# A change to a kernel

A Trainium2 kernel in raw Bass. Each change is traced through the code before it is run; then its result is given, and at the end why.

## The inputs

From the reference program:

~~~python
D_MODEL = 1024
BATCH = 1
SEQ = 256
DEPTH = 2
EPS = 1e-6
N_MEM = 256
MLSTM_HEADS = 4
MLSTM_DH = 128
MLSTM_W = MLSTM_HEADS * MLSTM_DH
MLSTM_CHUNK = 128
CONV_W = 4
M_INIT = -1e30
DIL_PATTERNS = ((128, 1), (512, 4), (2048, 16))
DIL_HEADS_PER_GROUP = 4
DIL_DH = 64
DIL_W = 3 * DIL_HEADS_PER_GROUP * DIL_DH
DIL_OUT_W = DIL_HEADS_PER_GROUP * DIL_DH
Q_BLOCK = 128
MEM_HEADS = 4
MEM_DH = 128
MEM_W = MEM_HEADS * MEM_DH
N_BRANCH = 3
IN_SPLITS = (MLSTM_W, MLSTM_W, MLSTM_W, MLSTM_W, 2 * MLSTM_HEADS, DIL_W, DIL_W, DIL_W, MEM_W, N_BRANCH * D_MODEL)
IN_COLS = 4 * MLSTM_W + 2 * MLSTM_HEADS + 3 * DIL_W + MEM_W + N_BRANCH * D_MODEL
D_FF = 11 * D_MODEL // 4
N_EXPERTS = 8
TOP_K = 2
D_FF_EXPERT = 7 * D_MODEL // 2
MOE_TOKEN_BLOCK = 128
N_DENSE = (DEPTH + 1) // 2
N_MOE = DEPTH // 2
kernel_name = 'hybrid_mlstm_dilated_memory_moe'
_drawn_inputs = setup_inputs
def setup_inputs(seed: int = 0) -> dict:
    key = jax.random.key(seed)
    ks = jax.random.split(key, 24)
    def nrm(k, shape, scale):
        return jax.random.normal(k, shape, jnp.float32) * scale
    def gain(k, shape):
        return 1.0 + 0.02 * jax.random.normal(k, shape, jnp.float32)
    b_i = nrm(ks[4], (DEPTH, MLSTM_HEADS), 0.1)
    b_f = 3.0 + nrm(ks[5], (DEPTH, MLSTM_HEADS), 0.5)
    return {
        'x': nrm(ks[0], (BATCH, SEQ, D_MODEL), 1.0),
        'mem': nrm(ks[1], (BATCH, N_MEM, D_MODEL), 1.0),
        'norm_mix': gain(ks[2], (DEPTH, D_MODEL)),
        'w_in': nrm(ks[3], (DEPTH, D_MODEL, IN_COLS), D_MODEL ** -0.5),
        'conv_qk': nrm(ks[6], (DEPTH, CONV_W, 2 * MLSTM_W), CONV_W ** -0.5),
        'b_gate_if': jnp.concatenate([b_i, b_f], axis=-1),
        'mlstm_norm': gain(ks[7], (DEPTH, MLSTM_W)),
        'norm_mem': gain(ks[8], (DEPTH, D_MODEL)),
        'w_mem_kv': nrm(ks[9], (DEPTH, D_MODEL, 2 * MEM_W), D_MODEL ** -0.5),
        'w_br_m': nrm(ks[10], (DEPTH, MLSTM_W, D_MODEL), MLSTM_W ** -0.5),
        'w_br_d': nrm(ks[11], (DEPTH, DIL_OUT_W, D_MODEL), DIL_OUT_W ** -0.5),
        'w_br_x': nrm(ks[12], (DEPTH, MEM_W, D_MODEL), MEM_W ** -0.5),
        'w_out': nrm(ks[13], (DEPTH, D_MODEL, D_MODEL), D_MODEL ** -0.5),
        'norm_ffn': gain(ks[14], (DEPTH, D_MODEL)),
        'ffn_w_gate': nrm(ks[15], (N_DENSE, D_MODEL, D_FF), D_MODEL ** -0.5),
        'ffn_w_up': nrm(ks[16], (N_DENSE, D_MODEL, D_FF), D_MODEL ** -0.5),
        'ffn_w_down': nrm(ks[17], (N_DENSE, D_FF, D_MODEL), D_FF ** -0.5),
        'moe_router': nrm(ks[18], (N_MOE, D_MODEL, N_EXPERTS), D_MODEL ** -0.5),
        'moe_w_gate': nrm(ks[19], (N_MOE, N_EXPERTS, D_MODEL, D_FF_EXPERT), D_MODEL ** -0.5),
        'moe_w_up': nrm(ks[20], (N_MOE, N_EXPERTS, D_MODEL, D_FF_EXPERT), D_MODEL ** -0.5),
        'moe_w_down': nrm(ks[21], (N_MOE, N_EXPERTS, D_FF_EXPERT, D_MODEL), D_FF_EXPERT ** -0.5),
        'norm_final': gain(ks[22], (D_MODEL,)),
    }
def setup_inputs(seed=0):
    import zlib
    import numpy as np
    out = dict(_drawn_inputs(seed))
    spreads = {}
    factors = {'mlstm_norm': 14.449, 'norm_mem': 8.0, 'norm_final': 7.981, 'norm_ffn': 4.315}
    for name, (base, spread) in spreads.items():
        noise = np.random.default_rng([zlib.crc32(name.encode()), seed]).standard_normal(out[name].shape)
        drawn = base * np.exp(spread * noise) if base else spread * noise
        out[name] = __import__('jax').numpy.asarray(drawn.astype(out[name].dtype))
    for name, factor in factors.items():
        out[name] = (out[name] * factor).astype(out[name].dtype)
    return out
~~~

## The kernel

This version passes the check below. Parts that the changes do not touch are left out, as marked.

~~~python
import concourse.bass as bass
from concourse import mybir
from contextlib import ExitStack
def hybrid_trunk(nc: bass.Bass, x_in, mem_in, norm_mix, w_in, conv_qk, b_gate_if, mlstm_norm, norm_mem,
                 w_mem_kv, w_br_m, w_br_d, w_br_x, w_out, norm_ffn, ffn_w_gate, ffn_w_up, ffn_w_down,
                 moe_router, moe_w_gate, moe_w_up, moe_w_down, norm_final, out):
    f32, f32r, i32 = mybir.dt.float32, mybir.dt.float32r, mybir.dt.int32
    ALU, ACT, AX = mybir.AluOpType, mybir.ActivationFunctionType, mybir.AxisListType
    P = 128
    S, D = x_in.shape[1], x_in.shape[2]
    L = w_in.shape[0]
    TT, KT = S // P, D // P
    NM = mem_in.shape[1]
    MH, MD = 4, 128
    MW = MH * MD
    XH, XD = 4, 128
    XW = XH * XD
    DG, DHG, DD = 3, 4, 64
    DW = DG * DHG * DD
    E = moe_router.shape[2]
# ... lines 21 to 27 stand in the diff
    C_VD = C_QD + 2 * DW
    C_QX = C_VD + DW
    C_G = C_QX + XW
    CH = 2048
    UC = CH // KT
    RAW, HI = 5, 4
    MRAW, MHI = 7, 7
    AHEAD, MAHEAD = 3, 3
    HC = 512
    def rows(w, k0, nk, c0, nc_):
        return w[k0 * P:(k0 + nk) * P, c0:c0 + nc_].rearrange("(t p) n -> p t n", p=P)
    chunks = []
# ... lines 40 to 45 left out
    def mixer_plan(l):
        mem = w_mem_kv[l]
        units = [(i * UC, "F", ("km", i)) for i in range(XW // UC)] + [(XW + i * UC, "T", ("vm", i)) for i in range(XW // UC)]
        for i, (c0, form, to) in enumerate(units):
# ... lines 50 to 56 left out
        def add(kind, c0, width, form):
# ... lines 58 to 86 left out
        for s, (c0, n, form, to) in enumerate(units):
            plan.append(("unit", dict(c=chunk(w, 0, KT, c0, n), form=form, to=to, l=l, ex=extras.pop(s, []), src="x")))
        assert not extras
        for pos, (b, wb, kt) in enumerate(((1, w_br_d[l], DHG * DD // P), (0, w_br_m[l], MW // P), (2, w_br_x[l], XW // P))):
# ... lines 91 to 120 left out
    NJ = FE // HC
# ... lines 122 to 127 left out
    EC = len(moe_chunks)
    assert EC % MRAW == 0 and EC % MHI == 0
    ctx = ExitStack()
    with ctx:
        base = (nc.sbuf_base + 31) // 32 * 32
        top = [base]
        def at(name, shape, dt=f32, off=None):
            size = 4
            for n in shape[1:]:
                size *= n
            if off is None:
                off = top[0]
                top[0] += (size + 31) // 32 * 32
            return nc.alloc_sbuf_tensor_at(name, shape, dt, offset=off)
        raw = [at(f"raw{i}", [P, CH]) for i in range(RAW)]
        lo = [at(f"w_lo{i}", [P, CH], f32r, off=base + i * CH * 4) for i in range(RAW)]
        hi = [at(f"w_hi{i}", [P, CH], f32r) for i in range(HI)]
# ... lines 145 to 149 left out
        xn = at("x_normed", [P, TT, D])
# ... lines 151 to 193 left out
        junk = at("junk", [P, TT, D], off=f0)
        sg = at("silu_g", [P, 2, HC], off=f0)
        hh = at("hidden", [P, 2, HC], off=f0 + 4096)
# ... lines 197 to 200 left out
        yhi = at("y_hi", [P, D], f32r, off=r1 + 8192)
        ylo = at("y_lo", [P, D], f32r, off=r1 + 12288)
# ... lines 203 to 209 left out
        ident = at("ident", [P, P])
        identr = at("ident_r", [P, P], f32r)
        ones = at("ones", [P, P])
# ... lines 213 to 218 left out
        NCW, NROWS = L * 4 * 8, L * 4 * 8 + 3 * L * KT
        cwn = at("channel_rows", [NROWS, P], off=r1 + 2048)
# ... lines 221 to 225 left out
        ss = at("mean_sq_halves", [P, TT, 2])
        var = at("var", [P, TT])
# ... lines 228 to 233 stand in the diff
        ef = at("exp_f", [P, TT, MH])
# ... lines 235 to 253 left out
        lg = at("logits", [P, TT, E])
# ... lines 255 to 271 left out
        gs = at("slot_gate", [P, 1])
        flag = at("overflow", [P, 1], i32)
        assert top[0] <= nc.sbuf_usable_end, (top[0], nc.sbuf_usable_end)
        ps = nc.alloc_psum_tensor("ps", [P, 8, HC], f32)
# ... lines 276 to 279 left out
        hi_done, lo_done, chunk_used = sem("hi_done"), sem("lo_done"), sem("chunk_used")
        ident_made, bif_loaded = sem("ident_made"), sem("gate_bias_loaded")
        consts_loaded, consts_made, masks_made = sem("consts_loaded"), sem("consts_made"), sem("masks_made")
        cw_psum, cw_ready = sem("conv_w_psum"), sem("conv_w_ready")
# ... lines 284 to 286 left out
        rstd_ready, normed = sem("rstd_diag_ready"), sem("normed")
        tr_psum, tr_hi, tr_lo = sem("transposed"), sem("transposed_hi"), sem("transposed_lo")
        unit_done, unit_act, unit_dve = sem("unit_done"), sem("unit_read_act"), sem("unit_read_dve")
# ... lines 290 to 306 left out
        m_pick, m_gath, m_xehi, m_xelo, m_putp, m_put, m_y, m_scat, m_added = (sem("moe_" + n) for n in ("pick", "gathered", "xe_hi", "xe_lo", "put_psum", "put", "y", "scattered", "added"))
        squares, m_squares = sem("mean_squares"), sem("moe_mean_squares")
        xn_hi, xn_lo = sem("x_normed_hi"), sem("x_normed_lo")
        m_gsp = sem("moe_slot_gate_parts")
        m_yhi, m_gs = sem("moe_y_hi"), sem("moe_slot_gate")
        out_stored = sem("out_stored")
        gunits = []
        for kind, a in plan:
# ... lines 315 to 326 left out
        for kind, a in plan:
# ... lines 328 to 342 left out
        for kind, a in plan:
# ... lines 344 to 354 left out
        def view(t, n, kt):
            return t[:, 0:n * kt].rearrange("p (k n) -> p k n", k=kt)
        new, n_rstd, seen = {}, {}, 0
        for kind, a in plan:
# ... lines 359 to 361 left out
            elif kind == "xt":
                new[a["src"]] = a["tr"]
# ... lines 364 to 369 stand in the diff
        HT_ORDER = [4, 2, 3, 0, 1]
# ... lines 371 to 380 left out
        def evac(l, kind, i=None):
# ... lines 382 to 393 left out
        def _(eng):
# ... lines 395 to 408 left out
            def experts(r):
                with eng.Fori(0, E) as e:
                    for k, (kind, j, part) in enumerate(moe_chunks):
                        eng.wait_ge(chunk_used, e * EC + (NDC + r * E * EC + k - MRAW + 1))
                        w = {"g": moe_w_gate, "u": moe_w_up, "d": moe_w_down}[kind][0][bass.ds(e, 1)]
                        if kind == "d":
                            k0 = 4 * j + 2 * part
                            src = w[:, k0 * P:(k0 + 2) * P, 0:D]
                            dst = view(raw_moe[k % MRAW], D, 2)
                        else:
                            src = w[:, 4 * part * P:4 * (part + 1) * P, j * HC:(j + 1) * HC]
                            dst = view(raw_moe[k % MRAW], HC, 4)
                        eng.dma_start(dst, src.rearrange("e (t p) n -> p (e t) n", p=P))\
                           .then_inc(moe_loaded[k % MRAW], 16)
            experts(0)
            eng.wait_ge(flag_ready, 1)
# ... lines 425 to 434 stand in the diff
            def link(ins):
                n[0] += 1
                ins.then_inc(pool_seq, 1)
                eng.wait_ge(pool_seq, n[0])
# ... lines 439 to 474 left out
            eng.wait_ge(tr_psum, tr_ht[L - 1][4] + 1)
# ... lines 476 to 482 stand in the diff
                eng.tensor_tensor(xnlo[:, t, :], xn[:, t, :], xnhi[:, t, :].bitcast(f32), ALU.subtract).then_inc(xn_lo, 1)
# ... lines 484 to 486 left out
        def _(eng):
            n = [0]
            def link(ins):
                n[0] += 1
                ins.then_inc(act_seq, 1)
                eng.wait_ge(act_seq, n[0])
            def act(dst, src, func=ACT.Copy, **kw):
                return eng.activation(dst, src, func, **kw)
            def split_hi(c):
# ... lines 496 to 498 left out
                kt, n_ = chunks[c][1:]
# ... lines 500 to 505 stand in the diff
                eng.wait_ge(chunk_used, e * EC + (NDC + r * E * EC + m - MHI + 1))
                act(hi_moe[m % MHI][:, :], raw_moe[m % MRAW][:, :]).then_inc(hi_done, 1)
            def mean_square(scratch, t, h):
                cols = slice(h * HC, (h + 1) * HC)
                return act(scratch[:, t, cols], x[:, t, cols], ACT.Square, scale=D ** -0.5, accum_out=ss[:, t, h:h + 1])
            def transposed_hi(tr, bank, dst):
                eng.wait_ge(tr_psum, tr + 1)
                act(dst, ps[:, bank, :]).then_inc(tr_hi, 1)
            def xt(a):
                dst = mthi if a["src"] == "mem" else xthi
# ... lines 516 to 522 left out
            def unit(a):
                (kind, i), l, u = a["to"], a["l"], a["u"]
                eng.wait_ge(*product[u])
                src = ps[:, u % 2, :]
                fm2 = src.rearrange("p (f s) -> p f s", f=2)
                cols = slice(i * UC, (i + 1) * UC)
                if kind in ("km", "qx", "qd", "kd"):
                    dst = {"km": kmT, "qx": qx, "qd": qd, "kd": kd}[kind]
                    act(dst[:, 2 * i:2 * i + 2, :], fm2).then_inc(unit_act, 1)
                elif kind in ("vm", "vd"):
                    act({"vm": vm, "vd": vd}[kind][:, :, cols], fm2).then_inc(unit_act, 1)
                elif kind == "vml":
                    act(vaug[:, :, 2 * i:2 * i + 2, 0:MD],
                        src.rearrange("p (t h d) -> p t h d", t=TT, h=2)).then_inc(unit_act, 1)
                elif kind in ("qm", "km2"):
# ... lines 538 to 540 left out
                    act(convx[:, ci % 2, :, 3:3 + S], fm2).then_inc(unit_act, 1)
                elif kind == "om":
                    act(so[:, :, cols], fm2, ACT.Tanh, scale=0.5).then_inc(unit_act, 1)
                elif kind == "g":
# ... lines 545 to 552 stand in the diff
                    act(ef[:, :, :], ef[:, :, :], ACT.Ln, bias=1.0).then_inc(if_ln, 1)
                if kind == "route":
# ... lines 555 to 561 stand in the diff
            def extra(name, k, l, a):
                pt = slots_mem * l + k + (XH if name[0] == "d" else 0)
                mix = mixes * l + k + {"m": 0, "d": XH + MH}.get(name[0], 0)
# ... lines 565 to 629 left out
            def hidden_hi(r, e, j):
                eng.wait_ge(m_tp, e * NJ + (r * E * NJ + j + 1))
                act(hThi[:, j % 2, :], ps[:, 4 + j % 2, :]).then_inc(m_thi, 1)
# ... lines 633 to 636 left out
            def experts(r):
                for m in range(0 if r else AHEAD, MAHEAD):
                    split_hi_moe(r, 0, m)
                gathered_hi(r, 0)
                with eng.Fori(0, E) as e:
                    act(warm[:, :], ident[:, 0:1], ACT.Silu)
                    for k, (kind, j, part) in enumerate(moe_chunks):
                        if kind == "g" and part == 1:
                            eng.wait_ge(chunk_used, e * EC + (NDC + r * E * EC + k + 1))
                            if j >= 2:
                                eng.wait_ge(m_hid, e * NJ + (r * E * NJ + j - 1))
                            act(sg[:, j % 2, :], ps[:, 2 * (j % 2), :], ACT.Silu).then_inc(m_silu, 1)
                            if j:
                                hidden_hi(r, e, j - 1)
# ... lines 651 to 658 stand in the diff
                            split_hi_moe(r, e, k + MAHEAD)
                        else:
                            with eng.If(e < E - 1):
# ... lines 662 to 690 stand in the diff
            XT = (xthi, xtlo)
            def weights(c):
                kt, n_ = chunks[c][1:]
                return view(hi[c % HI], n_, kt), view(lo[c % RAW], n_, kt)
# ... lines 695 to 701 stand in the diff
                if first and k % 2 == 0 and a.get("fresh") is not None:
                    eng.wait_ge(tr_lo, a["fresh"] + k // 2 + 1)
            def unit(a):
                c, u, l = a["c"], a["u"], a["l"]
                kt, n_ = chunks[c][1:]
                w = weights(c)
                wait_bank(eng, u)
                xT = (mthi, mtlo) if a["src"] == "mem" else XT
                if a["form"] == "F":
                    for f in range(n_ // P):
                        for k in range(kt):
# ... lines 713 to 718 stand in the diff
                            xt_part(a, t == 0, k)
                            last = mm3(ps[:, u % 2, t * n_:(t + 1) * n_], parts(xT, slice(None), k, slice(t * P, (t + 1) * P)),
                                       parts(w, slice(None), k), k == 0, k == kt - 1)
                last.then_inc(chunk_used, 1)
# ... lines 723 to 729 stand in the diff
                    eng.wait_ge(unit_act, evac(l, "qx"))
                    if k >= 2:
                        eng.wait_ge(p_mem, XH * l + k - 1)
                    for t in range(TT):
                        last = mm(ps[:, 2 + k % 2, t * NM:(t + 1) * NM], [(qx[:, k, t * P:(t + 1) * P], kmT[:, k, :])])
                    last.then_inc(s_mem, 1)
                elif name == "memC":
                    eng.wait_ge(p_mem, XH * l + k + 1)
                    if pt:
# ... lines 739 to 745 stand in the diff
                    if mix:
# ... lines 747 to 757 left out
                elif name in ("brow", "mrow"):
                    n_ = 2 * l + (name == "mrow")
# ... lines 760 to 780 left out
                elif name in ("dS", "dR"):
# ... lines 782 to 789 left out
                    for g in ((0, 1) if name == "dS" else (2,)):
                        q_, k_ = qd[o:o + DD, 2 * g + tile, :], kd[o:o + DD, 2 * g + tile, :]
                        mm(ps[:, 2 + g % 2, 0:P], [(q_[:, 0:P], k_[:, 0:P])])
                        mm(ps[:, 2 + g % 2, P:3 * P], [(q_[:, P:S], k_)]).then_inc(s_d, 1)
                elif name == "dT":
                    eng.wait_ge(p_d, DHG * l + k + 1)
                    eng.wait_ge(pt_ready, pt)
                    if not k:
# ... lines 798 to 804 stand in the diff
                    eng.wait_ge(pt_ready, pt + 1)
# ... lines 806 to 811 left out
                elif name == "ht":
                    src, ks, _, _ = ht_src(k)
# ... lines 814 to 820 left out
                        eng.wait_ge(mix_read, mixes * (l + 1))
# ... lines 822 to 830 stand in the diff
                    keep_warm(16)
                eng.wait_ge(rstd_ready, a["rstd"])
                if a["src"] == "mem":
# ... lines 834 to 841 left out
                    eng.wait_ge(y_read, 4)
# ... lines 843 to 858 stand in the diff
                elif kind == "merged":
# ... lines 860 to 866 left out
                eng.wait_ge(lo_done, c + 1)
# ... lines 868 to 921 left out
            mm(ps[:, 7, 2 * E:3 * E], [(ones[:, :], sel[:, 0, :]), (ones[:, :], sel[:, 1, :])]).then_inc(route_pos, 1)
            def gather(r, e, first=False):
# ... lines 924 to 926 left out
                if first:
                    eng.wait_ge(xn_lo, TT)
                for k in range(KT):
                    last = mm(ps[:, 2 + k // 4, (k % 4) * P:(k % 4 + 1) * P],
# ... lines 931 to 940 stand in the diff
                        .then_inc(m_scat, 1)
# ... lines 942 to 958 stand in the diff
            def expert_chunk(r, e, k):
                kind, j, part = moe_chunks[k]
                eng.wait_ge(lo_done, e * EC + (NDC + r * E * EC + k + 1))
                if kind == "d":
                    w = view(hi_moe[k % MHI], D, 2), view(lo_moe[k % MRAW], D, 2)
                    if part == 0:
                        eng.wait_ge(m_tlo, e * NJ + (r * E * NJ + j + 1))
# ... lines 966 to 985 left out
                elif kind == "g":
# ... lines 987 to 991 left out
                    else:
                        eng.wait_ge(m_tlo, e * NJ + (r * E * NJ + j - 2))
                    hidden_T(r, e, j - 1)
                elif j == 1:
                    eng.wait_ge(m_added, e * 4 + (r * (E + 1) * 4 + 4))
# ... lines 997 to 1005 stand in the diff
        def _(eng):
            n = [0]
            def link(ins):
                n[0] += 1
                ins.then_inc(dve_seq, 1)
                eng.wait_ge(dve_seq, n[0])
            tt, ts, stt = eng.tensor_tensor, eng.tensor_scalar, eng.scalar_tensor_tensor
            def split_lo(c):
                if c >= NDC:
                    split_lo_moe(0, 0, c - NDC)
# ... lines 1016 to 1021 stand in the diff
                eng.wait_ge(hi_done, e * EC + (NDC + r * E * EC + m + 1))
                tt(lo_moe[m % MRAW][:, :], raw_moe[m % MRAW][:, :], hi_moe[m % MHI][:, :].bitcast(f32), ALU.subtract)\
                    .then_inc(lo_done, 1)
            def transposed_lo(tr, bank, dst, hi_):
                eng.wait_ge(tr_hi, tr + 1)
                tt(dst, ps[:, bank, :], hi_.bitcast(f32), ALU.subtract).then_inc(tr_lo, 1)
# ... lines 1028 to 1034 left out
            def mean_square(src, t, h):
                cols = slice(h * HC, (h + 1) * HC)
                return eng.tensor_tensor_reduce(xn[:, t, cols], src[:, t, cols], src[:, t, cols], 1.0 / D, 0.0,
                                                ALU.mult, ALU.add, ss[:, t, h:h + 1])
# ... lines 1039 to 1041 left out
            def stats(n_):
                src, rd = (mem, rdm) if n_ == 0 else (x, rdx)
# ... lines 1044 to 1058 left out
            def xt(a):
                hi_, lo_ = (mthi, mtlo) if a["src"] == "mem" else (xthi, xtlo)
                for q in range(KT // 2):
                    eng.wait_ge(tr_hi, a["tr"] + q + 1)
                    for i in range(2):
                        k = 2 * q + i
                        last = stt(lo_[:, k, :], ps[:, 4 + q, i * S:(i + 1) * S], gain_col(a["n"], k), hi_[:, k, :].bitcast(f32),
                                   ALU.mult, ALU.subtract)
                    last.then_inc(tr_lo, 1)
# ... lines 1068 to 1074 stand in the diff
                    for f in range(2):
                        y = convy[:, ci % 2, f * S:(f + 1) * S]
                        xx = convx[:, ci % 2, f, j:j + S]
# ... lines 1078 to 1090 left out
            def unit(a):
                (kind, i), l, u = a["to"], a["l"], a["u"]
                cols = slice(i * UC, (i + 1) * UC)
                if kind == "om":
                    eng.wait_ge(unit_act, read_count(u))
                    link(ts(so[:, :, cols], so[:, :, cols], 0.5, 0.5, ALU.mult, ALU.add))
                elif kind == "g":
                    eng.wait_ge(unit_act, read_count(u))
                    v = gates[:, i // 4, :, (i % 4) * UC:(i % 4 + 1) * UC]
                    ts(v, v, 0.5, 0.5, ALU.mult, ALU.add).then_inc(gate_done, 1)
                elif kind == "if":
                    eng.wait_ge(unit_act, read_count(u))
# ... lines 1103 to 1108 stand in the diff
                    eng.wait_ge(if_ln, l + 1)
                    stt(lf[:, :, :], f_, 0.0, ef[:, :, :], ALU.min, ALU.subtract).then_inc(logf, 1)
                elif kind == "route":
                    route(u)
                for name, k in a["ex"]:
                    extra(name, k, l, a)
            def extra(name, k, l, a):
# ... lines 1116 to 1122 left out
                elif name in ("memE", "dE"):
                    eng.wait_ge(mix_psum, mix + 1)
                    link(eng.reciprocal(rec[:, :], den[:, k % 2, :]))
                    dst, w_ = (hx, XD) if name == "memE" else (hd, DD)
# ... lines 1127 to 1190 left out
                elif name in ("dS", "dR"):
                    eng.wait_ge(consts_made, 2)
                    for g in ((0, 1) if name == "dS" else (2,)):
                        eng.wait_ge(s_d, DG * (DHG * l + k) + g + 1)
                        tt(probs[:, k % 2, g, :], ps[:, 2 + g % 2, 0:3 * P], dmask[:, g, :], ALU.add).then_inc(d_masked, 1)
                    if name == "dR":
# ... lines 1197 to 1199 left out
                        ts(nb[:, k % 2, :], mx[:, k % 2, :], -(DD ** -0.5), None, ALU.mult).then_inc(max_d, 1)
                elif name == "ht":
                    _, _, dst, k0 = ht_src(k)
# ... lines 1203 to 1208 stand in the diff
                    own = lg[:, t, :].unsqueeze(2).broadcast_to([P, E, E])
                    tt(gt[:, :, :], others, own, ALU.is_gt)
                    link(tt(eq[:, :, :], others, own, ALU.is_equal))
                    link(tt(eq[:, :, :], eq[:, :, :], lt[:, :, :], ALU.mult))
                    link(tt(gt[:, :, :], gt[:, :, :], eq[:, :, :], ALU.add))
# ... lines 1214 to 1231 left out
            for kind, a in plan:
# ... lines 1233 to 1283 left out
                elif kind == "outproj" and a["q"] == 1:
                    for t in range(TT):
                        u = a["u"] + t
                        eng.wait_ge(*product[u])
                        cols = slice(a["h"] * HC, (a["h"] + 1) * HC)
# ... lines 1289 to 1298 left out
                elif kind == "ffn_end":
                    eng.wait_ge(chunk_used, chunk_of["down", NP_ - 1] + 1)
                    for t in range(TT):
                        for h in range(2):
                            cols = slice(h * HC, (h + 1) * HC)
# ... lines 1304 to 1312 left out
            def gathered_lo(r, e):
                eng.wait_ge(m_xehi, e + (r * E + 1))
                tt(xelo[:, :, :].rearrange("p k s -> p (k s)"), ps[:, 2:4, :].rearrange("p a b -> p (a b)"),
                   xehi[:, :, :].rearrange("p k s -> p (k s)").bitcast(f32), ALU.subtract).then_inc(m_xelo, 1)
            def hidden_lo(r, e, j):
                eng.wait_ge(m_thi, e * NJ + (r * E * NJ + j + 1))
# ... lines 1319 to 1331 stand in the diff
                    split_lo_moe(r, 0, m)
                gathered_lo(r, 0)
                with eng.Fori(0, E) as e:
                    for k, (kind, j, part) in enumerate(moe_chunks):
                        if kind == "g" and part == 1:
                            if j == 0:
                                scattered(r, e)
                            else:
                                hidden_lo(r, e, j - 1)
                            if j == 3:
                                with eng.If(e < E - 1):
                                    picks(r, e + 1)
                        if kind == "u" and part == 1:
                            eng.wait_ge(chunk_used, e * EC + (NDC + r * E * EC + k + 1))
                            eng.wait_ge(m_silu, e * NJ + (r * E * NJ + j + 1))
                            tt(hh[:, j % 2, :], ps[:, 2 * (j % 2) + 1, :], sg[:, j % 2, :], ALU.mult).then_inc(m_hid, 1)
                        if kind == "d" and part == 0 and j == 0:
                            eng.wait_ge(m_putp, e + (r * E + 1))
# ... lines 1350 to 1357 stand in the diff
                            split_lo_moe(r, e, k + MAHEAD)
# ... lines 1359 to 1372 stand in the diff
            normed_rows(1, gain_f)
# ... lines 1374 to 1392 left out
~~~

## The check

Each version is built for the chip and then run in the instruction-level simulator with its race detector on. The run must end, and the outputs must be finite and agree with the reference within bounds. A version can fail by a data race, a semaphore race, a deadlock, NaN or inf, wrong values, a read of memory that it has not written, or a refusal by the build. The simulator fills memory that was never written with NaN and refuses most reads of bytes that still belong to an earlier tile.

## Change 1, to the kernel above

~~~diff
--- before.py
+++ after.py
@@ -21,7 +21,7 @@
     FF = ffn_w_gate.shape[2]
     FE = moe_w_gate.shape[3]
     EPS, NEG = 1e-6, -1e30
-    assert TT == 2 and NM == S and MD == P and XD == P and E == 8
+    assert TT == 2 and NM == S and MD == P and XD == P and E == 2 * MH == 8
     C_QM, C_KM, C_VM, C_OM = 0, MW, 2 * MW, 3 * MW
     C_IF = 4 * MW
     C_QD = C_IF + 2 * MH
@@ -228,6 +228,7 @@
         nt = at("newton", [P, TT])
         nti = at("half_bits", [P, TT], i32)
         rstd = at("rstd", [P, TT])
+        two = at("narrow_products", [P, TT, 2 * E])
         ifr = at("if_raw", [P, TT, 2 * MH])
         ifb = at("if_pre", [P, TT, 2 * MH])
         nab = at("neg_abs_f", [P, TT, MH])
@@ -364,6 +365,9 @@
                 a["rstd"] = n_rstd[0 if a["src"] == "mem" else a["n"]]
             elif kind in ("unit", "gate"):
                 a["fresh"] = new.pop(a.get("src", "x"), None)
+        def narrow(c):
+            kt, n_ = chunks[c][1:]
+            return hi[c % HI][:, 0:2 * kt * n_].rearrange("p (k b n) -> p k b n", k=kt, b=2)
         def gain_col(n, k):
             i = NCW + (n % 3 * L + n // 3) * KT + k
             return cw[:, i:i + 1]
@@ -425,10 +429,11 @@
             over = eng.value_load(flag[0:1, 0:1], min_val=0, max_val=1)
             with eng.If(over > 0):
                 experts(1)
-            for t in range(TT):
-                eng.wait_ge(normed, TT + t + 1)
-                eng.dma_start(out[0, t * P:(t + 1) * P, :], xn[:, t, :]).then_inc(out_stored, 16)
-            eng.wait_ge(out_stored, 16 * TT)
+            for i in range(2 * TT):
+                t, cols = i // 2, slice(i % 2 * HC, (i % 2 + 1) * HC)
+                eng.wait_ge(normed, 2 * TT + i + 1)
+                eng.dma_start(out[0, t * P:(t + 1) * P, cols], xn[:, t, cols]).then_inc(out_stored, 16)
+            eng.wait_ge(out_stored, 16 * 2 * TT)
         @block.gpsimd
         def _(eng):
             n = [0]
@@ -476,7 +481,7 @@
             eng.dma_start(gain[:, :], norm_ffn[L - 1].partition_broadcast(P)).then_inc(gain_loaded, 16)
             eng.wait_ge(merged_ready, 4 * L)
             eng.memset(yhi[:, :].bitcast(f32), 0.0)
-            eng.memset(ylo[:, :].bitcast(f32), 0.0).then_inc(m_y, 1)
+            eng.memset(ylo[:, :].bitcast(f32), 0.0).then_inc(m_y, 2)
             eng.memset(put[:, :, :].bitcast(f32), 0.0).then_inc(m_put, 1)
             for t in range(TT):
                 eng.wait_ge(xn_hi, t + 1)
@@ -500,6 +505,9 @@
                 eng.wait_ge(raw_loaded[c % RAW], 16 * (c // RAW + 1))
                 if c >= HI:
                     eng.wait_ge(chunk_used, c - HI + 1)
+                if n_ <= 2 * MH:
+                    act(narrow(c)[:, :, 0, :], view(raw[c % RAW], n_, kt)).then_inc(hi_done, 1)
+                    return
                 act(hi[c % HI][:, 0:kt * n_], raw[c % RAW][:, 0:kt * n_]).then_inc(hi_done, 1)
             def split_hi_moe(r, e, m):
                 eng.wait_ge(moe_loaded[m % MRAW], e * (16 * EC // MRAW) + 16 * (m // MRAW + 1 + r * E * EC // MRAW))
@@ -545,8 +553,7 @@
                     b, q = i // 4, i % 4
                     act(gates[:, b, :, q * UC:(q + 1) * UC], fm2, ACT.Tanh, scale=0.5).then_inc(unit_act, 1)
                 else:
-                    w, dst = (2 * MH, ifr) if kind == "if" else (E, lg)
-                    act(dst[:, :, :], src[:, 0:TT * w].rearrange("p (t n) -> p t n", t=TT)).then_inc(unit_act, 1)
+                    act(two[:, :, :], src[:, 0:2 * TT * E].rearrange("p (t n) -> p t n", t=TT)).then_inc(unit_act, 1)
                 if kind == "if":
                     eng.wait_ge(if_neg, l + 1)
                     link(act(ef[:, :, :], nab[:, :, :], ACT.Exp))
@@ -555,7 +562,7 @@
                     eng.wait_ge(route_sel, 1)
                     act(eg[:, :, :], eg[:, :, :], ACT.Exp).then_inc(route_exp, 1)
                     for t in range(TT):
-                        eng.wait_ge(normed, t + 1)
+                        eng.wait_ge(normed, 2 * (t + 1))
                         act(xnhi[:, t, :], xn[:, t, :]).then_inc(xn_hi, 1)
                 for name, k in a["ex"]:
                     extra(name, k, l, a)
@@ -651,8 +658,9 @@
                         if kind == "u" and part == 1 and j == 1:
                             eng.wait_ge(m_putp, e + (r * E + 1))
                             act(put[:, :, :].rearrange("p t s -> p (t s)"), ps[:, 5, 0:TT * P]).then_inc(m_put, 1)
+                        if k == EC - 4:
+                            hidden_hi(r, e, NJ - 1)
                         if k == EC - 3:
-                            hidden_hi(r, e, NJ - 1)
                             with eng.If(e < E - 1):
                                 gathered_hi(r, e + 1)
                         if k + MAHEAD < EC:
@@ -662,29 +670,25 @@
                                 split_hi_moe(r, e, k + MAHEAD)
                     eng.wait_ge(chunk_used, e * EC + (NDC + (r * E + 1) * EC))
                     eng.wait_ge(m_gs, e + (r * E + 1))
-                    act(yhi[:, :], ps[:, 6:8, :].rearrange("p a b -> p (a b)"), scale=gs[:, 0:1]).then_inc(m_yhi, 1)
+                    for h in range(2):
+                        act(yhi[:, h * HC:(h + 1) * HC], ps[:, 6 + h, :], scale=gs[:, 0:1]).then_inc(m_yhi, 1)
                 for i in range(4):
                     eng.wait_ge(m_added, (r + 1) * (E + 1) * 4 - 3 + i)
-                    mean_square(junk, i // 2, i % 2).then_inc(m_squares, 1)
-            experts(0)
+                    mean_square(junk, i % 2, i // 2).then_inc(m_squares, 1)
             eng.wait_ge(flag_ready, 1)
             over = eng.value_load(flag[0:1, 0:1], min_val=0, max_val=1)
+            experts(0)
             with eng.If(over > 0):
                 experts(1)
         @block.tensor
         def _(eng):
-            CNT=[0]
-            def cm(f,*a,**k):
-                r_=f(*a,**k)
-                CNT[0]=r_.ins.name
-                return r_
             def mm3(dst, a, b, first, last):
-                cm(eng.matmul, dst, a[0], b[0], start=first, stop=False)
-                cm(eng.matmul, dst, a[0], b[1], start=False, stop=False)
-                return cm(eng.matmul, dst, a[1], b[0], start=False, stop=last)
+                eng.matmul(dst, a[0], b[0], start=first, stop=False)
+                eng.matmul(dst, a[0], b[1], start=False, stop=False)
+                return eng.matmul(dst, a[1], b[0], start=False, stop=last)
             def mm(dst, pairs):
                 for i, (a, b) in enumerate(pairs):
-                    last = cm(eng.matmul, dst, a, b, start=i == 0, stop=i == len(pairs) - 1)
+                    last = eng.matmul(dst, a, b, start=i == 0, stop=i == len(pairs) - 1)
                 return last
             def parts(pair, *index):
                 return tuple(t[index] for t in pair)
@@ -695,7 +699,7 @@
             def transposes(bank, src, ks):
                 for i, k in enumerate(ks):
                     for t in range(TT):
-                        last = cm(eng.transpose, ps[:, bank, (i * TT + t) * P:(i * TT + t + 1) * P],
+                        last = eng.transpose(ps[:, bank, (i * TT + t) * P:(i * TT + t + 1) * P],
                                              src[:, t, k * P:(k + 1) * P], ident[:, :])
                 last.then_inc(tr_psum, 1)
             def xt_part(a, first, k):
@@ -713,6 +717,19 @@
                             xt_part(a, f == 0, k)
                             last = mm3(ps[:, u % 2, f * S:(f + 1) * S], parts(w, slice(None), k, slice(f * P, (f + 1) * P)),
                                        parts(xT, slice(None), k), k == 0, k == kt - 1)
+                elif n_ <= 2 * MH:
+                    w2 = narrow(c)
+                    for t in range(TT):
+                        o = t * 2 * n_
+                        for k in range(kt):
+                            xt_part(a, t == 0, k)
+                            xk = parts(xT, slice(None), k, slice(t * P, (t + 1) * P))
+                            both = w2[:, k, :, :].rearrange("p b n -> p (b n)")
+                            if k == 0:
+                                eng.matmul(ps[:, u % 2, o:o + 2 * n_], xk[0], both, start=True, stop=False)
+                            last = eng.matmul(ps[:, u % 2, o:o + n_], xk[1], w2[:, k, 0, :], start=False, stop=False)
+                            if k:
+                                last = eng.matmul(ps[:, u % 2, o:o + 2 * n_], xk[0], both, start=False, stop=k == kt - 1)
                 else:
                     for t in range(TT):
                         for k in range(kt):
@@ -723,7 +740,6 @@
                 for name, k in a["ex"]:
                     extra(name, k, l, a)
             def extra(name, k, l, a):
-                print('STEP',CNT[0],'ex',name,k)
                 pt = slots_mem * l + k + (XH if name[0] == "d" else 0)
                 mix = mixes * l + k + {"m": XH if name[:2] == "ml" else 0, "d": XH + MH}.get(name[0], 0)
                 if name == "memA":
@@ -739,7 +755,7 @@
                         eng.wait_ge(pt_ready, pt)
                     pv = probs[:, k % 2, 0:2, :].rearrange("p a b -> p (a b)")
                     for i in range(4):
-                        last = cm(eng.transpose, ps[:, 5, i * P:(i + 1) * P], pv[:, i * P:(i + 1) * P], ident[:, :])
+                        last = eng.transpose(ps[:, 5, i * P:(i + 1) * P], pv[:, i * P:(i + 1) * P], ident[:, :])
                     last.then_inc(pt_psum, 1)
                 elif name == "memE":
                     eng.wait_ge(pt_ready, pt + 1)
@@ -798,7 +814,7 @@
                         eng.wait_ge(rows_read, 2 * l + 2)
                     for b in range(3):
                         for g in range(DG):
-                            last = cm(eng.transpose, ps[:, 5 + b, g * P:(g + 1) * P],
+                            last = eng.transpose(ps[:, 5 + b, g * P:(g + 1) * P],
                                                  probs[:, k % 2, g, b * P:(b + 1) * P], ident[:, :])
                     last.then_inc(pt_psum, 1)
                 elif name == "dE":
@@ -822,9 +838,9 @@
                     if HT_ORDER.index(k) >= 2:
                         eng.wait_ge(tr_lo, a["tr"][k] - 1)
                     transposes(ht_bank(k), src, ks)
-            def keep_warm(n_):
+            def keep_warm(n_, bank=3):
                 for _ in range(n_):
-                    cm(eng.matmul, ps[:, 3, 0:P], ones[:, :], ones[:, :], start=True, stop=True)
+                    eng.matmul(ps[:, bank, 0:P], ones[:, :], ones[:, :], start=True, stop=True)
             def normed_transposes(a):
                 src, rd = (mem, rdm) if a["src"] == "mem" else (x, rdx)
                 if a["n"] % 3 == 2:
@@ -843,16 +859,15 @@
                 for q in range(KT // 2):
                     for i in range(2):
                         for t in range(TT):
-                            last = cm(eng.matmul, ps[:, 4 + q, (i * TT + t) * P:(i * TT + t + 1) * P],
+                            last = eng.matmul(ps[:, 4 + q, (i * TT + t) * P:(i * TT + t + 1) * P],
                                               src[:, t, (2 * q + i) * P:(2 * q + i + 1) * P], rd[:, t, :],
                                               start=True, stop=True)
                     last.then_inc(tr_psum, 1)
             eng.wait_ge(ident_made, 1)
             keep_warm(8)
             eng.wait_ge(consts_loaded, 64)
-            cm(eng.transpose, ps[:, 3, 0:NROWS], cwn[:, :], ident[0:NROWS, 0:NROWS]).then_inc(cw_psum, 1)
+            eng.transpose(ps[:, 3, 0:NROWS], cwn[:, :], ident[0:NROWS, 0:NROWS]).then_inc(cw_psum, 1)
             for kind, a in plan:
-                print('STEP',CNT[0],kind,a.get('to',''),a.get('ex',''))
                 l = a.get("l")
                 if kind == "xt":
                     normed_transposes(a)
@@ -931,10 +946,11 @@
                               [(v[:, t, k * P:(k + 1) * P], pick[:, t, :]) for t in range(TT) for v in (xnhi, xnlo)])
                 last.then_inc(m_gath, 1)
             def scatter(r, e):
-                eng.wait_ge(m_y, e + (r * (E + 1) + 1))
                 eng.wait_ge(m_put, e + (r * (E + 1) + 1))
                 for i in range(4):
-                    t, h = i // 2, i % 2
+                    h, t = i // 2, i % 2
+                    if t == 0:
+                        eng.wait_ge(m_y, e * 2 + (r * (E + 1) * 2 + h + 1))
                     if i >= 2:
                         eng.wait_ge(m_added, e * 4 + (r * (E + 1) * 4 + i - 1))
                     mm(ps[:, 4 + i % 2, :], [(put[:, t, :], v[:, h * HC:(h + 1) * HC]) for v in (yhi, ylo)])\
@@ -942,17 +958,19 @@
             def hidden_T(r, e, j):
                 eng.wait_ge(m_hid, e * NJ + (r * E * NJ + j + 1))
                 for i in range(4):
-                    last = cm(eng.transpose, ps[:, 4 + j % 2, i * P:(i + 1) * P], hh[:, j % 2, i * P:(i + 1) * P], ident[:, :])
+                    last = eng.transpose(ps[:, 4 + j % 2, i * P:(i + 1) * P], hh[:, j % 2, i * P:(i + 1) * P], ident[:, :])
                 last.then_inc(m_tp, 1)
             def experts_all(r):
                 gather(r, 0, first=True)
+                keep_warm(10, bank=1)
                 with eng.Fori(0, E) as e:
                     eng.wait_ge(m_xelo, e + (r * E + 1))
                     for k in range(EC):
                         expert_chunk(r, e, k)
-                        if k == EC - 3:
+                        if k == EC - 4:
                             eng.wait_ge(m_tlo, e * NJ + (r * E * NJ + NJ - 2))
                             hidden_T(r, e, NJ - 1)
+                        if k == EC - 3:
                             with eng.If(e < E - 1):
                                 gather(r, e + 1)
                 scatter(r, E)
@@ -997,9 +1015,9 @@
                     for t in range(TT):
                         mm(ps[:, 5, t * P:(t + 1) * P], [(pick[:, t, :], identr[:, :])])
                     mm(ps[:, 5, TT * P:TT * P + 2], [(pick[:, t, :], curg[:, t, :]) for t in range(TT)]).then_inc(m_putp, 1)
-            experts_all(0)
             eng.wait_ge(flag_ready, 1)
             over = eng.value_load(flag[0:1, 0:1], min_val=0, max_val=1)
+            experts_all(0)
             with eng.If(over > 0):
                 experts_all(1)
         @block.vector
@@ -1016,6 +1034,10 @@
                     return
                 kt, n_ = chunks[c][1:]
                 eng.wait_ge(hi_done, c + 1)
+                if n_ <= 2 * MH:
+                    tt(narrow(c)[:, :, 1, :], view(raw[c % RAW], n_, kt), narrow(c)[:, :, 0, :].bitcast(f32),
+                       ALU.subtract).then_inc(lo_done, 1)
+                    return
                 tt(lo[c % RAW][:, 0:kt * n_], raw[c % RAW][:, 0:kt * n_], hi[c % HI][:, 0:kt * n_].bitcast(f32),
                    ALU.subtract).then_inc(lo_done, 1)
             def split_lo_moe(r, e, m):
@@ -1068,7 +1090,9 @@
             def normed_rows(i, gain_):
                 eng.wait_ge(gain_loaded, 16 * (i + 1))
                 for t in range(TT):
-                    stt(xn[:, t, :], x[:, t, :], rstd[:, t:t + 1], gain_[:, :], ALU.mult, ALU.mult).then_inc(normed, 1)
+                    for cols in (slice(0, HC), slice(HC, D)):
+                        stt(xn[:, t, cols], x[:, t, cols], rstd[:, t:t + 1], gain_[:, cols], ALU.mult, ALU.mult)\
+                            .then_inc(normed, 1)
             def conv(l, ci, u):
                 eng.wait_ge(unit_act, read_count(u))
                 for j in (3, 2, 1, 0):
@@ -1103,6 +1127,7 @@
                     link(eng.memset(convx[:, :, :, 0:3], 0.0))
                     if l == 0:
                         eng.wait_ge(bif_loaded, 16)
+                    link(tt(ifr[:, :, :], two[:, :, 0:E], two[:, :, E:2 * E], ALU.add))
                     link(tt(ifb[:, :, :], ifr[:, :, :], bif[:, l:l + 1, :].broadcast_to([P, TT, 2 * MH]), ALU.add))
                     f_ = ifb[:, :, MH:2 * MH]
                     stt(nab[:, :, :], f_, -1.0, f_, ALU.mult, ALU.min).then_inc(if_neg, 1)
@@ -1203,6 +1228,7 @@
                     transposed_lo(a["tr"][k], ht_bank(k), *(dst[i][:, k0:k0 + 2, :].rearrange("p k s -> p (k s)") for i in (1, 0)))
             def route(u):
                 eng.wait_ge(unit_act, read_count(u))
+                link(tt(lg[:, :, :], two[:, :, 0:E], two[:, :, E:2 * E], ALU.add))
                 for t in range(TT):
                     link(eng.tensor_reduce(m1[:, t:t + 1], lg[:, t, :], AX.X, ALU.max))
                     others = lg[:, t, :].unsqueeze(1).broadcast_to([P, E, E])
@@ -1319,13 +1345,13 @@
                 tt(hTlo[:, j % 2, :], ps[:, 4 + j % 2, :], hThi[:, j % 2, :].bitcast(f32), ALU.subtract).then_inc(m_tlo, 1)
             def scattered(r, e):
                 for i in range(4):
-                    t, h = i // 2, i % 2
+                    h, t = i // 2, i % 2
                     eng.wait_ge(m_scat, e * 4 + (r * (E + 1) * 4 + i + 1))
                     cols = slice(h * HC, (h + 1) * HC)
                     tt(x[:, t, cols], ps[:, 4 + i % 2, :], x[:, t, cols], ALU.add).then_inc(m_added, 1)
             def experts(r):
                 if r:
-                    eng.memset(ylo[:, :].bitcast(f32), 0.0).then_inc(m_y, 1)
+                    eng.memset(ylo[:, :].bitcast(f32), 0.0).then_inc(m_y, 2)
                     eng.memset(put[:, :, :].bitcast(f32), 0.0).then_inc(m_put, 1)
                 picks(r, 0)
                 for m in range(0 if r else AHEAD, MAHEAD):
@@ -1350,8 +1376,9 @@
                             eng.tensor_copy(gs2[:, :], ps[:, 5, TT * P:TT * P + 2]).then_inc(m_gsp, 1)
                             eng.wait_ge(m_gsp, e + (r * E + 1))
                             tt(gs[:, :], gs2[:, 0:1], gs2[:, 1:2], ALU.add).then_inc(m_gs, 1)
+                        if k == EC - 4:
+                            hidden_lo(r, e, NJ - 1)
                         if k == EC - 3:
-                            hidden_lo(r, e, NJ - 1)
                             with eng.If(e < E - 1):
                                 gathered_lo(r, e + 1)
                         if k + MAHEAD < EC:
@@ -1359,14 +1386,16 @@
                         else:
                             with eng.If(e < E - 1):
                                 split_lo_moe(r, e, k + MAHEAD)
-                    eng.wait_ge(m_yhi, e + (r * E + 1))
-                    stt(ylo[:, :], ps[:, 6:8, :].rearrange("p a b -> p (a b)"), gs[:, 0:1], yhi[:, :].bitcast(f32),
-                        ALU.mult, ALU.subtract).then_inc(m_y, 1)
+                    for h in range(2):
+                        cols = slice(h * HC, (h + 1) * HC)
+                        eng.wait_ge(m_yhi, e * 2 + (r * E * 2 + h + 1))
+                        stt(ylo[:, cols], ps[:, 6 + h, :], gs[:, 0:1], yhi[:, cols].bitcast(f32),
+                            ALU.mult, ALU.subtract).then_inc(m_y, 1)
                 scattered(r, E)
                 eng.wait_ge(m_squares, 4 * (r + 1))
-            experts(0)
             eng.wait_ge(flag_ready, 1)
             over = eng.value_load(flag[0:1, 0:1], min_val=0, max_val=1)
+            experts(0)
             with eng.If(over > 0):
                 experts(1)
             row_scale()
~~~

### Trace

1. The diff in order.
 - Assertion `E == 2 * MH == 8`.
 - New SBUF tile `two` [P,2,16], 128 bytes per partition; helper `narrow(c)` over `hi[c % HI]`, 2*8*8 = 128 columns.
 - Output stored in four half rows on `normed` and `out_stored`.
 - Pool's and DVE's `ylo` memsets raise `m_y` by 2.
 - ACT and DVE split an 8-wide chunk into interleaved hi/lo; PE gets a narrow branch; ACT copies 32 PSUM columns into `two`; DVE adds halves into `ifr` and `lg`.
 - ACT's `normed` wait becomes `2 * (t + 1)`; `normed_rows` works by halves.
 - Hidden block NJ-1 moves from k = EC-3 to EC-4 on PE, ACT, DVE.
 - `yhi`/`ylo` made by halves from banks 6 and 7; scatter goes h outer, t inner.
 - The flag load moves before `experts(0)` on ACT, PE, DVE; `keep_warm(10, bank=1)` is added; `cm` and the prints go.

2. Could the narrow chunk tear its weights? ACT writes `narrow(c)[:, :, 0, :]`, shape [P,8,8], matching `view(raw[c % RAW], 8, 8)`. DVE waits `hi_done, c + 1`, then writes slot b=1 and raises `lo_done`. PE has `eng.wait_ge(lo_done, c + 1)`. The next writer of the same hi slot is chunk c+4 (for the router's chunk, c+7), which waits `chunk_used` at c+1, raised on PE's last matmul of chunk c. The raw slot is read by DVE before `lo_done`, so its reload cannot overtake. Both writes go to an f32r tile and the subtract reads it bitcast to f32, as the wide path does. No gap.

3. Are the accumulation flags sound? For t=0, o=0: k=0 issues `both` with start=True on columns 0:16, then x_lo*w_hi on 0:8. For k=1..7, x_lo*w_hi on 0:8, then x_hi*both on 0:16, with stop at k=7. All bits used without start were set by the first matmul. For t=1, o=16, start=True clears the bank's bits, but the Trainium skill's PSUM page says bits go, not data, and group t=0 is finished. `last` is the k=7 wide matmul, in order on PE. Columns 0:8 hold hi*hi + lo*hi, and 8:16 hold hi*lo; their sum is the old three-product result.

4. Who writes `two` before it is read, and can it be overwritten early? ACT copies 2*2*8 = 32 columns as (t=2, n=16) and raises `unit_act`; DVE waits `read_count(u)` before `tt(ifr, two[0:E], two[E:2E])`. That add is linked, and `if_neg` follows it. ACT waits `if_neg, l + 1` in the same unit, so the layer 1 write and the route write both come after the previous read. `lg` is now written by DVE and linked before `tensor_reduce`. Closed by `if_neg`.

5. `normed` counts: the first call raises 1..4, so ACT's waits 2 and 4 cover rows t=0 and t=1 whole. The second raises 5..8; sync waits 5,6,7,8 for (0,h0),(0,h1),(1,h0),(1,h1), DVE's loop order. Four stores give 64 = `16 * 2 * TT`.

6. `m_y` by hand. Pool gives 2; each expert gives 2. Scatter e=0 waits 1 and 2. Scatter e=1 waits 3 (expert 0, half 0) and 4. Scatter e=8 waits 17 and 18; the total is 18. For r=1, e=0 waits 19 and 20; the DVE memset brings 20. The `m_yhi` waits are 1,2 for e=0 and 15,16 for e=7. An increment of 2 on a compute instruction: the skill's overview gives 1 for compute semaphores, and the programming interface takes a value in `then_inc`; this leaves a small doubt about the build.

7. Do ACT and DVE meet in one bank? ACT reads bank 6, raises `m_yhi`, and reads bank 7; DVE then reads bank 6, and reads bank 7 only after the second raise. PE may start scatter half 0 in bank 4 while DVE writes `ylo` columns 512:1024; the matmul reads 0:512 only. Scatter also waits for half 1 before it ends.

8. Scatter order: i=0..3 gives (h,t) = (0,0),(0,1),(1,0),(1,1) on PE and DVE alike; the bank stays `4 + i % 2`, so the `m_added` waits i-1 still free the right bank. ACT's final squares wait 33..36 and take t=i%2, h=i//2, the same order. Any bank waits in the unprinted lines of the `g` branch see the same bank sequence.

9. Does EC-4 come too early? EC = 42 and NJ = 7. `moe_chunks` is unprinted, so the placement of u6 before EC-4 cannot be read directly. A tail of d5 then d6 would put u6 part 1 at 37 or earlier, with hidden transpose 6 after chunk 38. PE waits `m_hid` 7; DVE raises it once chunk 37 is used. ACT's `hidden_hi(6)` waits `m_tp` 7, DVE's `hidden_lo(6)` waits `m_thi` 7. Chunk 38 needs `lo_done` made at DVE trip 35, and chunk 39 at trip 36, both before the new wait. Bank 4's previous reader is j=4, covered by `m_tlo` count 5. hThi slot 0 was last read for d4, before d5 on PE. No cycle appears, and d6 still waits for `m_tlo` 7.

10. Gather e+1 stays at EC-3, behind the transpose that waited on hidden 6, so banks 2 and 3 are as free as before.

11. Does the warm-up write bank 1 under a reader? It follows `gather(r, 0, first=True)`, which waits `xn_lo, TT`. Pool raises that after `xn_hi`, which ACT raises after its route copy and after `route_sel`, hence after DVE's use. The other parity's unit was read before the row scale behind route's inputs. Then chunk u0 starts bank 1 on PE itself with its own start. For r=1, bank 1's last reader is DVE's hidden 6, already awaited through `m_hid`. It closes on `xn_lo`.

12. Could the moved flag wait deadlock? The producer of `flag_ready` is unprinted. The flag is an overflow of routing slots, whose inputs (`route_pos`, selections) precede experts on PE, ACT and DVE; nothing printed makes it depend on an expert. If Pool raises it, its printed work waits only on earlier signals. The loaded value is held across a `Fori`, ordinary for a value.

13. Removing `cm` leaves the same calls; `last` still carries the return value. `weights(c)` for a narrow chunk builds an unused view.

14. Weighing: no printed count or bank fails. The riskiest new access is DVE reading bank 6 while ACT reads bank 7, closed by `eng.wait_ge(m_yhi, e * 2 + (r * E * 2 + h + 1))`. The remaining doubts are the unseen flag producer and the increment of 2. A pass is forecast.

Verdict before the run: it passes the check (chance of passing: 86 in 100).

### Result

The version passed the check.

## Why change 1 passed

A near version failed with a data race:

~~~text
PsumBankConflict: PSUM bank conflict (core 0): Activation READ(ps) and the earlier PE WRITE(ps) both use PSUM bank 3, partitions 0-31, and nothing orders them: the earlier instruction is PE instruction #5818 and engine Activation is only synchronized with PE instructions through #5808.
Prior Instruction I-8974 :  PE Matmult out=[dt.float32@ps_set+1536:[[4096, 128], [1, 128]]] in=[dt.float32@ones_124_set:[[128, 128], [1, 128]], dt.float32@ones_124_set:[[128, 128], [1, 128]]] start_tensor_calc=True stop_tensor_calc=True tile_size=(128, 128) tile_position=(0, 0) 
[cut]
~~~

From that version to this one (the hunks that bear on the fault; 8 others are left out):

~~~diff
--- before.py
+++ after.py
@@ -845,7 +839,7 @@
                         eng.wait_ge(tr_lo, a["tr"][k] - 1)
                     transposes(ht_bank(k), src, ks)
-            def keep_warm(n_):
+            def keep_warm(n_, bank=3):
                 for _ in range(n_):
-                    cm(eng.matmul, ps[:, 3, 0:P], ones[:, :], ones[:, :], start=True, stop=True)
+                    eng.matmul(ps[:, bank, 0:P], ones[:, :], ones[:, :], start=True, stop=True)
             def normed_transposes(a):
                 src, rd = (mem, rdm) if a["src"] == "mem" else (x, rdx)
@@ -966,9 +959,9 @@
                 eng.wait_ge(m_hid, e * NJ + (r * E * NJ + j + 1))
                 for i in range(4):
-                    last = cm(eng.transpose, ps[:, 4 + j % 2, i * P:(i + 1) * P], hh[:, j % 2, i * P:(i + 1) * P], ident[:, :])
+                    last = eng.transpose(ps[:, 4 + j % 2, i * P:(i + 1) * P], hh[:, j % 2, i * P:(i + 1) * P], ident[:, :])
                 last.then_inc(m_tp, 1)
             def experts_all(r):
                 gather(r, 0, first=True)
-                keep_warm(10)
+                keep_warm(10, bank=1)
                 with eng.Fori(0, E) as e:
                     eng.wait_ge(m_xelo, e + (r * E + 1))
~~~

The easiest place to break is the new warm-up behind `gather(r, 0, first=True)`. The gather writes banks 2 and 3 (`ps[:, 2 + k // 4, ...]`) and raises `m_gath`. That presumably releases ACT's `gathered_hi`, whose body is left out, and DVE's `gathered_lo` reads `ps[:, 2:4, :]` behind it. PE then issues ten matmuls with no wait between.

The near version called `keep_warm(10)`, which wrote bank 3, columns 0:128. The message shows that: PE #5818 writes `ps_set+1536` from `ones`, while Activation is synchronized only through #5808. The distance is ten, so #5808 is likely the gather's signalling matmul, #5818 the last warm-up matmul, and the read likely `gathered_hi`. Besides the conflict, the warm-up would overwrite gathered columns.

This version has `keep_warm(10, bank=1)`, which leaves both gathered banks alone. At r=0 the gather's `xn_lo` wait follows ACT's route copy. At r=1 the last printed reader of bank 1 is DVE's product for j=6, already awaited on `m_hid` in `hidden_T`. The next printed reader is DVE's j=0 product, which waits for `chunk_used`.

The rule, from the message and the Trainium skill's PSUM page, is that two engines may not meet unordered in one bank and quadrant.

The trace in hindsight. Step 11 decided it: bank 1 has no outstanding reader at the warm-up. It did not say why banks 2 and 3 are barred there, and step 14 ranked the banks 6 and 7 reads as riskier. Recounted: `m_y` totals 18 and continues at 19 and 20; `m_yhi` ends at 15 and 16; the last `m_added` waits are 33 to 36; EC is 42. Step 9 on the order of `moe_chunks`, step 12 on the producer of `flag_ready`, and step 11 on the other parity's unit rest on left-out lines. The pass settles for the check that the increment of 2 is accepted and that the moved flag wait does not hang. The chip was not run.

To carry over. When filler matmuls are added after a producer has signalled its PSUM banks ready, list the engines still reading each bank and confirm that the filler's bank has no reader left unawaited.
